# A change to a kernel

A Trainium2 kernel in raw Bass. Each change is traced through the code before it is run; then its result is given, and at the end why.

## The inputs

From the reference program:

~~~python
D_MODEL = 1024
BATCH = 1
SEQ = 256
DEPTH = 2
HEAD_DIM = 64
ROT_DIM = HEAD_DIM // 4
ROPE_THETA = 500000.0
EPS = 1e-6
Q_BLOCK = 128
A_HEADS = 4
IDX_HEADS = 8
IDX_DIM = 64
INDEX_TOPK = 256
B_HEADS = 4
MOBA_BLOCK = 256
MOBA_TOPK = 3
MOBA_Q_CHUNK = 16
C_HEADS = 4
C_VDIM = 2 * HEAD_DIM
D_FF = 2816
WIDTH_A = A_HEADS * HEAD_DIM
WIDTH_B = B_HEADS * HEAD_DIM
WIDTH_C = C_HEADS * C_VDIM
MIX_WIDTH = WIDTH_A + WIDTH_B + WIDTH_C
IN_SPLITS = (A_HEADS * HEAD_DIM, HEAD_DIM, HEAD_DIM, IDX_HEADS * IDX_DIM, IDX_DIM, IDX_HEADS,
             B_HEADS * HEAD_DIM, B_HEADS * HEAD_DIM, B_HEADS * HEAD_DIM,
             C_HEADS * 2 * HEAD_DIM, C_HEADS * 2 * HEAD_DIM, C_HEADS * C_VDIM,
             D_MODEL, D_MODEL, D_MODEL)
IN_WIDTH = sum(IN_SPLITS)
SSD_EXPAND = 2
SSD_D_INNER = SSD_EXPAND * D_MODEL
SSD_HEAD_DIM = 64
SSD_HEADS = SSD_D_INNER // SSD_HEAD_DIM
SSD_GROUPS = 4
SSD_HPG = SSD_HEADS // SSD_GROUPS
SSD_STATE = 128
SSD_CONV = 4
SSD_CHUNK = 128
def setup_inputs(seed=0):
    out = dict(first_inputs(seed))
    for name, value in second_inputs(seed + 1).items():
        if name != "x":
            out[name + "_2"] = value
    return out
def setup_inputs(seed=0):
    import zlib
    import numpy as np
    out = dict(_drawn_inputs(seed))
    spreads = {}
    factors = {'diff_subln_g': 3.215,
     'ln_ffn1_2': 5.673,
     'ln_mix_2': 3.231,
     'conv_b_2': 4.037,
     'ssd_norm_2': 19.364,
     'q_lora_norm_2': 8.0,
     'kv_lora_norm_2': 8.0,
     'q_norm_2': 8.0,
     'k_norm_2': 8.0,
     'ln_ffn2_2': 6.806,
     'd_skip_2': 8.0}
    for name, (base, spread) in spreads.items():
        noise = np.random.default_rng([zlib.crc32(name.encode()), seed]).standard_normal(out[name].shape)
        drawn = base * np.exp(spread * noise) if base else spread * noise
        out[name] = __import__('jax').numpy.asarray(drawn.astype(out[name].dtype))
    for name, factor in factors.items():
        out[name] = (out[name] * factor).astype(out[name].dtype)
    return out
~~~

## The kernel

This version passes the check below. Parts that the changes do not touch are left out, as marked.

~~~python
import concourse.bass as bass
from concourse import mybir
import numpy as np
import contextlib
F32 = mybir.dt.float32
F32R = mybir.dt.float32r
I32 = mybir.dt.int32
ALU = mybir.AluOpType
ACT = mybir.ActivationFunctionType
AX = mybir.AxisListType
T, DM, DF = 256, 1024, 2816
NP = DF // 256
NS, NR = 3, 3
# ... lines 14 to 19 left out
CUT = {0: 4, 1: 2}
# ... lines 21 to 37 stand in the diff
for _l in range(2):
    PHASES += [("ffn", _l, 2), ("mix2", _l, 0), ("ffn", _l, 3)]
# ... lines 40 to 52 left out
    def then_inc(self, sem, n):
        return self
class Lane:
# ... lines 56 to 59 left out
    def done(self, *name):
        self.n += 1
        if name:
            assert self.eng is not None or name not in self.names, name
            self.names[name] = self.n
        return self.sem, 1
    def also(self, *name):
        self.names[name] = self.n
    def last(self):
        return self.sem, self.n
    def wait_ge(self, sem, n):
        if self.held.get(id(sem), 0) < n:
            self.held[id(sem)] = n
            if self.eng is not None:
                self.eng.wait_ge(sem, n)
    def matmul(self, o, l, r, start, stop):
        return self.eng.matmul(o, l, r, start=start, stop=stop) if self.eng else Said()
    def transpose(self, o, v, ident):
        return self.eng.transpose(o, v, ident) if self.eng else Said()
    def activation(self, o, v, f, **kw):
        return self.eng.activation(o, v, f, **kw) if self.eng else Said()
    def tensor_tensor(self, o, a, b, op):
        return self.eng.tensor_tensor(o, a, b, op) if self.eng else Said()
    def tensor_scalar(self, o, a, s1, s2, op0, op1=None):
# ... lines 84 to 86 left out
    def stt(self, o, a, s, b, op0, op1):
        return self.eng.scalar_tensor_tensor(out=o, in0=a, scalar=s, in1=b, op0=op0, op1=op1) if self.eng else Said()
# ... lines 89 to 99 left out
    def max(self, o, v):
        return self.eng.max(o, v) if self.eng else Said()
    def match_replace(self, o, m, v, x):
        return self.eng.match_replace(o, m, v, x) if self.eng else Said()
    def dma_start(self, o, v):
        return self.eng.dma_start(o, v) if self.eng else Said()
class Task:
    def __init__(self, what, key, banks=(), bufs=()):
        self.what, self.key, self.banks, self.bufs = what, key, banks, bufs
class Steps:
    def __init__(self, n):
        self.before, self.after = [[] for _ in range(n)], [[] for _ in range(n)]
        self.asked = []
# ... lines 113 to 120 stand in the diff
                t.banks = tuple((n + i) % 4 for i in range(m))
                n += m
        return self
# ... lines 124 to 128 left out
FT_AT = (23, 1)
# ... lines 130 to 138 stand in the diff
    add(2, 1, "qi")
    add(3, 1, "tr", ("qi", 0), 1)
    add(3, 1, "tr", ("qi", 2), 1)
# ... lines 142 to 161 left out
    for kind, x, s, nm, tn, av in HEADS1:
        k = 1 if kind == "c" else 2
        pt = tuple((m + i) % 3 for i in range(k))
        before = [key for key, _ in had][-2:-1]
        last = [key for key, own in had if set(own) & set(pt)][-1:]
# ... lines 167 to 178 left out
    for h in range(4):
# ... lines 180 to 186 stand in the diff
    add(2, 0, "ev", "cq")
# ... lines 188 to 202 left out
    at = {}
    for s, (kind, j) in enumerate(mix2_tiles()):
# ... lines 205 to 251 left out
    for kind, j in MIX2:
# ... lines 253 to 256 left out
    last, n, out = {b: -1 for b in range(4, 8)}, 0, {}
    order = [("cq", 0), ("dkv", 0)]
    for kind, j in MIX2:
        order += [(kind, 2 * j), (kind, 2 * j + 1)] if kind == "ukv" else [(kind, j)]
    for key in order:
        if key[0] in ("xbc", "z"):
# ... lines 263 to 271 left out
def build(nc, I, consts, out, phases=PHASES):
# ... lines 273 to 276 left out
    def sb(name, shape, dt, off=None):
        size = (int(np.prod(shape[1:])) * mybir.dt.size(dt) + 31) // 32 * 32
        if off is None:
            off = where[0]
            where[0] += size
        return nc.alloc_sbuf_tensor_at(name, shape, dt, offset=1152 + off)
    PE, SC, VE, GP, SP = (Lane(sem(n)) for n in ("pe_done", "act_done", "dve_done", "pool_done", "sp_done"))
    known = {}
    def at(*name):
        return known[name] if known else (PE.sem, 1)
    ST = sb("ST", [128, NS, 2048], F32)
    WH = sb("WH", [128, NR, 2048], F32R)
    WL = sb("WL", [128, NR, 2048], F32R)
    XHL = sb("XHL", [128, 8, 2, T], F32R)
    XH, XL = XHL[:, :, 0, :], XHL[:, :, 1, :]
    X = sb("X", [128, 2, DM], F32)
    R2 = where[0]
    RH = sb("RH", [128, 16, T], F32R)
    RL = sb("RL", [128, 16, T], F32R)
    C = sb("C", [128, NCONST], F32)
    GC = sb("GC", [128, 4, 128], F32)
    RBC = sb("RBC", [128, T], F32)
    SM = sb("SM", [128, 320], F32)
# ... lines 300 to 302 left out
    ARENA = where[0]
    PS = ctx.enter_context(nc.psum_tensor("PS", [128, 8, 512], F32))
    def ar(name, shape, off, dt=F32):
        return sb(name, shape, dt, ARENA + off)
# ... lines 307 to 311 left out
    SS, SD, RR, RH2 = SM[:, 0:2], SM[:, 2:4], SM[:, 4:6], SM[:, 6:8]
    EPSC, HALFPI, SUBG, LE, GKQ = SM[:, 8:9], SM[:, 9:10], SM[:, 10:12], SM[:, 12:16], SM[:, 16:18]
    col = [18]
# ... lines 315 to 327 stand in the diff
    SQ = ar("SQ", [128, 2, 512], 32768)
    T1, T2 = ar("T1", [128, 2, 8, 16], 36864), ar("T2", [128, 2, 8, 16], 37888)
    QTA, KTA = ar("QTA", [128, 2, T], 38912), ar("KTA", [128, 1, T], 40960)
    QTB, KTB = ar("QTB", [128, 2, T], 41984), ar("KTB", [128, 2, T], 44032)
# ... lines 332 to 374 left out
    QKS, QKD, RQK, NRQ = small(32), small(32), small(32), small(16)
    SSM, RSC = small(2), small(2)
    assert col[0] <= 320
    plan, T0 = [], []
# ... lines 379 to 390 left out
        for what, i in FFN:
# ... lines 392 to 422 left out
        for kind, j in MIX2:
# ... lines 424 to 442 left out
    for kind, l, j in phases:
        T0.append(len(plan))
        if kind == "ffn":
            plan_ffn(l, j)
        elif kind == "mix1":
            plan_mix1(l)
# ... lines 449 to 457 stand in the diff
    s_st = [sem(f"st{i}_landed") for i in range(NS)]
    s_cut = {i: [sem(f"tile{i}_part{j}_landed") for j in range(n)] for i, n in CUT.items()}
    s_gain, s_x = sem("gains_landed"), [sem("x0_landed"), sem("x1_landed")]
    s_ident, s_const, s_out = sem("ident_landed"), sem("const_landed"), sem("out_stored")
# ... lines 462 to 464 left out
    landed, rounds = {}, [0] * NS
# ... lines 466 to 484 left out
    for gi, g in enumerate(groups):
# ... lines 486 to 490 left out
    NCONSTS = 16 * (1 + sum(len(g) for g in groups[1:]) + 8)
    def gcol(name, i=0):
        gi, r = rows[name]
        return GC[:, gi, r + i:r + i + 1]
    def gain(p, k):
        kind, l, j = phases[p]
# ... lines 497 to 504 left out
    OUT0 = {"mix1": 29, "mix2": 50}
# ... lines 506 to 508 left out
    TURNS = {"qi": (0, 0, 4, QTI), "ki": (1, 384, 1, KTI), "qa": (1, 0, 2, QTA), "ka": (1, 256, 1, KTA),
             "qb": (0, 0, 2, QTB), "kb": (0, 256, 2, KTB), "qc": (1, 0, 4, QTC), "kc": (0, 0, 4, KTC)}
    HEADS = {"misc": (1, 5, ((0, 4, 0), (4, 1, 1))), "qkb": (0, 8, ((0, 4, 2), (4, 4, 3))), "qc": (1, 8, ((0, 8, 4),)),
             "kc": (0, 8, ((0, 8, 5),))}
    GO = {"ffn": 33, "mix1": 33, "mix2": 54}
    def of(t):
        return slice(t * 128, (t + 1) * 128)
    def half(n):
        return slice(n * 512, (n + 1) * 512)
# ... lines 518 to 522 left out
    def x_left(p, own, h):
# ... lines 524 to 530 stand in the diff
            if b in freed:
                PE.wait_ge(*at(*freed[b]))
    def turn_x(e, p, own, h):
        src = X if not own else MG if phases[p][0] == "mix1" else M1
        for k in range(4 * h, 4 * h + 4):
            b = XBANKS[own][k]
            clear(b)
            for t in range(2):
                if own:
                    e.wait_ge(*at("m", p, t, k // 4))
                else:
                    x_ready(e, p, t, k // 4)
                m = e.transpose(PS[:, b, of(t)], src[:, t, k * 128:(k + 1) * 128], ident)
            m.then_inc(*e.done("xt", p, own, k))
            freed[b] = ("xl", p, own, k)
    def turn_gains(e, gi, b):
        clear(b)
        n = nrows[gi]
        e.transpose(PS[:, b, 0:n], ROWS[0:n, gi, :], ident[0:n, 0:n]).then_inc(*e.done("gt", gi))
        freed[b] = ("gc", gi)
    def r_row(e, p, b):
        clear(b)
        e.wait_ge(*at("rr", p))
        for t in range(2):
# ... lines 555 to 560 stand in the diff
            wh, wl = view(WH, tile), view(WL, tile)
# ... lines 562 to 589 stand in the diff
                if s == 0 and k == 3:
                    turn_x(e, p, "", 1)
                if tile in CUT:
                    e.wait_ge(*at("lo", tile, k * CUT[tile] // 8))
# ... lines 594 to 603 left out
    def wide(e, tile, hi, lo, ks, banks, first, last, cols, off=0):
        wh, wl = view(WH, tile), view(WL, tile)
# ... lines 606 to 612 left out
    def first_tile(e, p, banks, cols):
        for k in range(4):
# ... lines 615 to 617 left out
            wh, wl = view(WH, T0[p]), view(WL, T0[p])
# ... lines 619 to 624 left out
    def square_out(e, p, s):
        j = s - OUT0[phases[p][0]]
        h, n = j // 2, j % 2
        tile, banks = T0[p] + s, OBANKS[j % 2]
        wh, wl = view(WH, tile), view(WL, tile)
# ... lines 630 to 649 left out
    def tensor_qk(e, b, hh, qT, kT):
        r = slice(64 * hh, 64 * hh + 64)
        e.matmul(PS[:, b, 0:128], qT[r, 0:128], kT[r, 0:128], True, True)
        return e.matmul(PS[:, b, 128:384], qT[r, 128:256], kT[r, 0:256], True, True)
    def tensor_task1(e, p, w):
# ... lines 655 to 664 stand in the diff
            for c in range(c0, min(c0 + 2, n)):
# ... lines 666 to 668 left out
            m.then_inc(*e.done("tr", p, name, c0))
# ... lines 670 to 725 left out
            e.wait_ge(*at("lo", tile))
# ... lines 727 to 783 left out
        what, key, banks = w.what, w.key, w.banks
# ... lines 785 to 923 left out
            e.wait_ge(*at("lo", tile))
# ... lines 925 to 996 left out
    def tensor_program(e):
# ... lines 998 to 1002 left out
        for p, (kind, l, j) in enumerate(phases):
            if kind == "ffn":
                tensor_ffn(e, p)
            elif kind == "mix1":
# ... lines 1007 to 1009 left out
# ... lines 1010 to 1020 stand in the diff
        e.activation(WH[:, i, j * m:(j + 1) * m], ST[:, i, j * m:(j + 1) * m], ACT.Copy).then_inc(*e.done("hi", i, j))
    def gains_at(p):
        kind, l, j = phases[p]
        return rows["norm_g" if kind == "mix1" or kind == "ffn" and j < 2 else
                    "ln_mix" if kind == "mix2" else ("ln_ffn1", "ln_ffn2")[j - 2]][0]
    def split_x_hi(e, p, own, h):
# ... lines 1027 to 1030 left out
        for k in range(4 * h, 4 * h + 4):
            e.wait_ge(*at("xt", p, own, k))
            e.activation(XH[:, k, :], PS[:, XBANKS[own][k], 0:256], ACT.Copy,
                         scale=0.5 if own else gain(p, k)).then_inc(*e.done("xh", p, own, k))
    def rms(e, p):
        for t in range(2):
# ... lines 1037 to 1039 left out
            e.activation(JK[:, :], X[:, t, :], ACT.Square, accum_out=SS[:, t:t + 1]).then_inc(*e.done())
        e.wait_ge(*e.last())
        e.activation(SD, SS, ACT.Sqrt, bias=EPSC, scale=1.0 / DM).then_inc(*e.done("sd", p))
    def scalar_tables(e):
        e.wait_ge(*at("le"))
        e.activation(LE, LE, ACT.Exp).then_inc(*e.done("lexp"))
        for blk, (RC, RS, nf) in enumerate(((RC1, RS1, 8), (RC2, RS2, 32))):
# ... lines 1047 to 1078 stand in the diff
                    split_x_hi(e, p + 1, "", 0)
            else:
                weights_hi(e, t0 + s + 2)
# ... lines 1082 to 1093 stand in the diff
        if j == 0:
            split_x_hi(e, p, "o", 1)
        if j == 3 and p + 1 < len(phases):
            split_x_hi(e, p + 1, "", 0)
    def scalar_task1(e, p, w):
        what, key, banks = w.what, w.key, w.banks
# ... lines 1100 to 1114 left out
        elif what == "gate":
# ... lines 1116 to 1118 left out
            for t in range(2):
                e.activation(G3[:, key // 2, t, half(key % 2)], PS[:, b + t, :], ACT.Tanh,
                             scale=RH2[:, t:t + 1]).then_inc(*e.done("ev", p, key, t))
# ... lines 1122 to 1203 left out
        what, key, banks = w.what, w.key, w.banks
# ... lines 1205 to 1323 left out
        elif what in ("gate2", "gate1"):
# ... lines 1325 to 1391 left out
        for p, (kind, l, j) in enumerate(phases):
# ... lines 1393 to 1397 left out
                scalar_mix2(e, p)
# ... lines 1399 to 1407 stand in the diff
        c = slice(j * m, (j + 1) * m)
        e.wait_ge(*at("hi", i, j))
# ... lines 1410 to 1418 stand in the diff
            e.stt(XL[:, k, :], PS[:, XBANKS[own][k], 0:256], 0.5 if own else gain(p, k), XH[:, k, :].bitcast(F32),
                  ALU.mult, ALU.subtract).then_inc(*e.done("xl", p, own, k))
    def rms_end(e, p):
# ... lines 1422 to 1425 left out
        e.tensor_scalar(RH2, RR, 0.5, None, ALU.mult).then_inc(*e.done("rh2", p))
# ... lines 1427 to 1429 left out
        e.tensor_copy(RBC[:, :], PS[:, b, 0:256]).then_inc(*e.done("rbc", p))
    def gains_end(e, gi, b):
        e.wait_ge(*at("gt", gi))
        e.tensor_copy(GC[:, gi, 0:nrows[gi]], PS[:, b, 0:nrows[gi]]).then_inc(*e.done("gc", gi))
# ... lines 1434 to 1455 left out
    def vector_tables_end(e):
        e.wait_ge(*at("lexp"))
        for l in range(2):
            e.tensor_tensor(LNEG[:, l:l + 1], LE[:, 2 * l + 1:2 * l + 2], LE[:, 2 * l:2 * l + 1],
                            ALU.subtract).then_inc(*e.done())
        e.wait_ge(*e.last())
        for l in range(2):
            e.tensor_scalar(LNEG[:, l:l + 1], LNEG[:, l:l + 1], float(LAM0[l]), None, ALU.subtract).then_inc(*e.done("lam", l))
        for blk, (RC, RS, nf) in enumerate(((RC1, RS1, 8), (RC2, RS2, 32))):
            e.wait_ge(*at("cos", blk))
            e.tensor_scalar(RS[:, :, 0:nf], RS[:, :, nf:2 * nf], -1.0, None, ALU.mult).then_inc(*e.done())
# ... lines 1467 to 1526 stand in the diff
        h4 = U[u][:, :, 0:nh * 64].rearrange("p t (h d) -> p t h d", d=64)
        e.wait_ge(*at("hr", p, key))
        e.tensor_tensor(h4, h4, HR[:, 0:2 * nh].rearrange("p (t h) -> p t h", t=2).unsqueeze(3).to_broadcast([128, 2, nh, 64]),
                        ALU.mult).then_inc(*e.done("hmul", p, key))
        e.wait_ge(s_const, NCONSTS)
# ... lines 1532 to 1536 left out
    def rope1(e, p, u, h0, n):
# ... lines 1538 to 1540 left out
        e.wait_ge(*at("rope_tables", 0))
# ... lines 1542 to 1546 left out
        e.tensor_tensor(h4, a, b, ALU.add).then_inc(*e.done())
# ... lines 1548 to 1556 stand in the diff
                e.tensor_scalar(GC[:, 1 + i, 0:120], GC[:, 1 + i, 0:120], 0.5, None, ALU.mult).then_inc(*e.done())
                e.tensor_scalar(SUBG[:, i:i + 1], gcol("subln", i), float(1.0 - LAM0[i]), None, ALU.mult).then_inc(*e.done())
            e.also("gains")
        elif what == "ev":
            j, name = key
            b, cols = (4, 6)[j % 2] + 1, M1COLS[name]
            e.wait_ge(*at("tile", T0[p] + (1, 3, 5, 6, 8, 10, 12)[j]))
# ... lines 1564 to 1660 left out
        elif what == "ft":
            c = 4 + key
            e.wait_ge(*at("oh", p, c))
            e.stt(RL[:, c, :], PS[:, banks[0], 0:256], SUBG[:, l:l + 1], RH[:, c, :].bitcast(F32), ALU.mult,
                  ALU.subtract).then_inc(*e.done("ol", p, c))
# ... lines 1666 to 1676 stand in the diff
            residual(e, p, 0, 1, 2)
# ... lines 1678 to 1684 stand in the diff
                vector_tail(e, p, s)
                continue
            for w in MIX1S.before[s]:
                vector_task1(e, p, w)
            if s == 0:
# ... lines 1690 to 1696 stand in the diff
                vector_task1(e, p, w)
# ... lines 1698 to 1752 left out
        what, key, banks = w.what, w.key, w.banks
# ... lines 1754 to 1961 left out
    def vector_mix2(e, p):
        for s in range(54):
# ... lines 1964 to 1973 left out
            if s == 0:
# ... lines 1975 to 1981 stand in the diff
                vector_task2(e, p, w)
            if s in (45, 49):
                n = (s - 45) // 4
                for t in range(2):
                    v = G1[:, t, half(n)]
                    e.wait_ge(*at("tile", T0[p] + s))
                    e.wait_ge(*at("gate1", p, n, t))
                    e.stt(v, v, 1.0, PS[:, 4 + 2 * n + t, :], ALU.add, ALU.mult).then_inc(*e.done("g", p, t, n))
# ... lines 1990 to 1992 left out
    def vector_program(e):
# ... lines 1994 to 2000 left out
        for p, (kind, l, j) in enumerate(phases):
            if kind == "ffn":
                vector_ffn(e, p)
            elif kind == "mix1":
# ... lines 2005 to 2013 stand in the diff
            e.wait_ge(*at("ev", p, "qi", 1))
            rope1(e, p, 0, 0, 8)
            e.also("rope", p, "qi")
# ... lines 2017 to 2023 left out
        elif what == "hm":
            u, nh, _ = HEADS[key]
# ... lines 2026 to 2037 left out
    def pool_mix1(e, p):
        for s in range(33):
# ... lines 2040 to 2046 stand in the diff
            if s == 26:
                for n in range(2):
                    for t in range(2):
                        e.wait_ge(*at("g", p, 1, t, n))
                        e.tensor_tensor(MG[:, t, half(n)], MG[:, t, half(n)], G3[:, 1, t, half(n)],
                                        ALU.add).then_inc(*e.done("m1", p, t, n))
    def pool_task2(e, p, w):
        what, key = w.what, w.key
# ... lines 2055 to 2103 left out
        elif what == "gated":
# ... lines 2105 to 2111 left out
                e.tensor_tensor(SQS[:, :, :], SQS[:, :, :], SQT[:, :, :], ALU.add).then_inc(*e.done("sqs", p, key))
# ... lines 2113 to 2133 stand in the diff
                pool_mix2(e, p)
    def load_tile(e, i):
        k, cols, pieces = plan[i]
# ... lines 2137 to 2142 stand in the diff
    def load_part(e, i, j):
        k, cols, pieces = plan[i]
# ... lines 2145 to 2148 left out
    def load_x(e, n):
        e.dma_start(X[:, :, half(n)], I["x"][0].rearrange("(t p) c -> p t c", p=128)[:, :, half(n)]).then_inc(s_x[n], 16)
# ... lines 2151 to 2158 left out
        for gi in range(1, 4):
# ... lines 2160 to 2163 left out
        l, what = j // 4, j % 4
# ... lines 2165 to 2194 left out
    def sync_program(e):
# ... lines 2196 to 2205 left out
        for i in range(NS, NT):
            load_tile(e, i)
            for j in range(2 * (i - NS), 2 * (i - NS) + 2):
                if j < NCONSTS // 16:
# ... lines 2210 to 2225 stand in the diff
        lane.begin(None)
        program(lane)
    for lane, _ in programs:
        known.update({name: (lane.sem, n) for name, n in lane.names.items()})
    with ctx:
        with nc.Block() as block:
            @block.sync
            def _(e):
# ... lines 2234 to 2236 left out
            def _(e):
# ... lines 2238 to 2240 left out
            def _(e):
# ... lines 2242 to 2244 left out
            def _(e):
# ... lines 2246 to 2248 left out
            def _(e):
# ... lines 2250 to 2274 left out
~~~

## The check

Each version is built for the chip and then run in the instruction-level simulator with its race detector on. The run must end, and the outputs must be finite and agree with the reference within bounds. A version can fail by a data race, a semaphore race, a deadlock, NaN or inf, wrong values, a read of memory that it has not written, or a refusal by the build. The simulator fills memory that was never written with NaN and refuses most reads of bytes that still belong to an earlier tile.

## Change 1, to the kernel above

~~~diff
--- before.py
+++ after.py
@@ -21,17 +21,18 @@
 PIECES = {"ident": (0, 128), "cmask": (128, 384), "tri": (512, 128), "sel": (640, 32), "inv1": (672, 8),
           "inv2": (680, 32), "ones": (712, 128)}
 NCONST = 840
-FFN = [("g", 0), ("u", 0), ("g", 1), ("u", 1)]
-for _i in range(2, NP):
-    FFN += [("g", _i), ("u", _i), ("d", _i - 2)]
-FFN += [("d", NP - 2), ("d", NP - 1)]
+FFN = [(_w, _i) for _i in range(NP) for _w in ("g", "u")] + [("d", _i) for _i in range(NP)]
 UP_AT = {i: FFN.index(("u", i)) for i in range(NP)}
 GATE_AT = {i: FFN.index(("g", i)) for i in range(NP)}
+DOWN = 2 * NP
+HIDDEN_AT = [max(UP_AT[i] + 1, 3) for i in range(NP - 1)] + [UP_AT[NP - 1] + 2]
+PRODUCTS = (("m1", 0, "q", 1, 0), ("m2", 2, "q", 3, 1), ("m3", 6, "q", 2, 3), ("m6", 5, "t", 2, 6), ("m5", 3, "t", 0, 4),
+            ("m7", 4, "t", 1, 5), ("m4", 1, "t", 3, 2))
+MBANK = {_n: _b for _n, _, _, _, _b in PRODUCTS}
 MIX2 = [("xbc", 0), ("uq", 0), ("gate2", 0), ("uq", 1), ("uq", 2), ("ukv", 0), ("uq", 3), ("ukv", 1), ("xbc", 1),
         ("xbc", 2), ("gate2", 1), ("xbc", 3), ("xbc", 4), ("xbc", 5), ("xbc", 6), ("xbc", 7), ("xbc", 8), ("xbc", 9),
         ("xbc", 10), ("xbc", 11), ("mla", 0), ("mla", 1), ("z", 0), ("z", 1), ("z", 2), ("gate1", 0), ("z", 3),
         ("gate1", 1), ("z", 4), ("z", 5), ("z", 6), ("z", 7)]
-FFN_POOL, MIX1_POOL, MIX2_POOL = (), (), ()
 PHASES = []
 for _l in range(2):
     PHASES += [("ffn", _l, 0), ("mix1", _l, 0), ("ffn", _l, 1)]
@@ -113,8 +114,7 @@
     def add(self, step, where, what, key=None, nbanks=0, bufs=()):
         t = Task(what, key, nbanks, bufs)
         (self.before if where == 0 else self.after)[step].append(t)
-    def close(self):
-        n = 0
+    def close(self, n=0):
         for s in range(len(self.before)):
             for t in self.before[s] + self.after[s]:
                 m = t.banks
@@ -130,9 +130,6 @@
 def mix1_steps():
     S = Steps(33)
     add = S.add
-    add(0, 0, "setup", 1, 1)
-    add(0, 1, "setup", 2, 1)
-    add(1, 0, "setup", 3, 1)
     add(1, 1, "gains")
     for j, (s, name) in enumerate(((2, "qi"), (4, "misc"), (6, "qkb"), (7, "vb"), (9, "qc"), (11, "kc"), (13, "vc"))):
         add(s, 0, "ev", (j, name))
@@ -180,7 +177,7 @@
         add(*FT_AT, "ft", h, 1)
     for j in range(6):
         add(15 + 2 * j, 0, "gate", j)
-    return S.close()
+    return S.close(3)
 def mix2_steps():
     S = Steps(54)
     add = S.add
@@ -315,13 +312,20 @@
     def small(n):
         col[0] += n
         return SM[:, col[0] - n:col[0]]
-    ROWS, LP, LQ = ar("ROWS", [128, 4, 128], 0), ar("LP", [128, 2, 4, 64], 20480), ar("LQ", [128, 4, 64], 24576)
-    POS, POF = ar("POS", [128, 4], 28672, I32), ar("POF", [128, 4], 28704)
-    ANG = [ar("ANG0", [128, 3, 2, 8], 28736), ar("ANG1", [128, 3, 2, 32], 28992)]
-    GS, US = ar("GS", [128, 2, 2, T], 2048), ar("US", [128, 2, 2, T], 2048 + 4096)
-    GB, UB = ar("GB", [128, 2, T], 32768), ar("UB", [128, 2, T], 32768 + 2048)
-    HB = RH[:, :, :].rearrange("p (a b) t -> p a b t", b=2)
-    HL = RL[:, :, :].rearrange("p (a b) t -> p a b t", b=2)
+    ROWS, LP, LQ = ar("ROWS", [128, 4, 128], 0), ar("LP", [128, 2, 4, 64], 8192), ar("LQ", [128, 4, 64], 10240)
+    POS, POF = ar("POS", [128, 4], 11264, I32), ar("POF", [128, 4], 11296)
+    ANG = [ar("ANG0", [128, 3, 2, 8], 11328), ar("ANG1", [128, 3, 2, 32], 11520)]
+    GS = [ar(f"GS{i}", [128, 2, T], a)[:, :, :] for i, a in enumerate((79872, 18432))]
+    EB = ar("EB", [128, 2, T], 81920)
+    HPLACE = [R2 + 3584 * (8 - i) if i < 9 else ARENA + 32768 + 3584 * (10 - i) for i in range(NP)]
+    H8 = [sb(f"H8_{i}", [128, 1024], F32, a)[:, :] for i, a in enumerate(HPLACE)]
+    HL = [sb(f"HL{i}", [128, 1024], F32R, a)[:, 128:] for i, a in enumerate(HPLACE)]
+    HH = [ar(f"HH{i}", [128, 896], 40448 + 3584 * i, F32R)[:, :] for i in range(NP)]
+    TS = [ar(f"TS{i}", [128, 2048], 8192 * i)[:, :] for i in range(3)]
+    TL = [ar(f"TL{i}", [128, 2048], 8192 * i, F32R)[:, :] for i in range(3)]
+    TH = [ar("TH0", [128, 2048], 24576, F32R)[:, :]]
+    TH += [XHL[:, 4 * i:4 * i + 4].rearrange("p k a t -> p (k a t)") for i in range(2)]
+    UM = TS[2][:, 0:512]
     G3 = ar("G3", [128, 3, 2, DM], 0)
     U = [ar("U0", [128, 2, 512], 24576)[:, :, :], ar("U1", [128, 2, 512], 28672)[:, :, :]]
     MG = ar("MG", [128, 2, DM], 24576)
@@ -449,9 +453,7 @@
         else:
             plan_mix2(l)
     NT = len(plan)
-    POOLED = set()
-    for p, (kind, l, j) in enumerate(phases):
-        POOLED |= {T0[p] + s for s in {"ffn": FFN_POOL, "mix1": MIX1_POOL, "mix2": MIX2_POOL}[kind]}
+    SUMMED = {T0[p] + DOWN + i: (p, i) for p, (kind, _, _) in enumerate(phases) if kind == "ffn" for i in range(NP)}
     def view(W, i):
         k, cols, _ = plan[i]
         return W[:, i % NR, 0:k * cols].rearrange("p (k c) -> p k c", c=cols)
@@ -524,7 +526,7 @@
         if own:
             return T0[p] + {"mix1": 24, "mix2": 41}[phases[p][0]]
         kind = phases[p - 1][0]
-        return T0[p - 1] + (UP_AT[NP - 1] if kind == "ffn" else OUT0[kind] + 1 + 2 * h)
+        return T0[p - 1] + (DOWN + NP - 1 if kind == "ffn" else OUT0[kind] + 1 + 2 * h)
     freed = {}
     def clear(*banks):
         for b in banks:
@@ -555,6 +557,21 @@
             m = e.matmul(PS[:, b, of(t)], RR[:, t:t + 1].to_broadcast([128, 128]), ident, True, True)
         m.then_inc(*e.done("rrow", p))
         freed[b] = ("rbc", p)
+    def tensor_product(e, p, i, name, a, kind, c, b):
+        tile = T0[p] + DOWN + i
+        c = slice(c * 512, (c + 1) * 512)
+        if kind == "q":
+            wh, wl = WH[:, tile % NR, c], WL[:, tile % NR, c]
+        else:
+            wh, wl = TH[i % 3][:, c], TL[i % 3][:, c]
+            e.wait_ge(*at("tl", p, i))
+        e.wait_ge(*at("hl", p, i))
+        if i == 0:
+            clear(b)
+        fh, fl = HH[i][:, of(a)], HL[i][:, of(a)]
+        e.matmul(PS[:, b, :], fh, wh, i == 0, False)
+        e.matmul(PS[:, b, :], fh, wl, False, False)
+        return e.matmul(PS[:, b, :], fl, wh, False, i == NP - 1)
     def tensor_ffn(e, p):
         for s, (what, i) in enumerate(FFN):
             tile = T0[p] + s
@@ -562,28 +579,28 @@
             if tile not in CUT:
                 e.wait_ge(*at("lo", tile))
             if what == "d":
-                last = i == NP - 1
-                e.wait_ge(*at("hl", p, i))
-                for n in range(2):
-                    for t in range(2):
-                        b = 2 * n + t
-                        if i == 0:
-                            clear(b)
-                        for k in range(2):
-                            fh, fl = HB[:, i % 4, k, of(t)], HL[:, i % 4, k, of(t)]
-                            e.matmul(PS[:, b, :], fh, wh[:, k, half(n)], i == 0 and k == 0, False)
-                            e.matmul(PS[:, b, :], fh, wl[:, k, half(n)], False, False)
-                            m = e.matmul(PS[:, b, :], fl, wh[:, k, half(n)], False, last and k == 1)
-                        if last:
-                            m.then_inc(*e.done("o", p, t, n))
-                            freed[b] = ("x", p, t, n)
-                        elif n * t:
-                            m.then_inc(*e.done("tile", tile))
-                        if last and n == 1 and t == 0 and p + 1 < len(phases):
-                            turn_x(e, p + 1, "", 0)
-                if last:
-                    e.also("tile", tile)
+                if i < NP - 2:
+                    for name, a, kind, c, b in PRODUCTS:
+                        m = tensor_product(e, p, i, name, a, kind, c, b)
+                    m.then_inc(*e.done("tile", tile))
+                elif i == NP - 2:
+                    e.wait_ge(*at("lo", tile + 1))
+                    for name, a, kind, c, b in PRODUCTS:
+                        for j in (i, i + 1):
+                            m = tensor_product(e, p, j, name, a, kind, c, b)
+                        m.then_inc(*e.done(name, p))
+                        if name == "m3":
+                            e.also("tile", tile)
+                            e.also("tile", tile + 1)
+                    freed.update({0: ("um", p), 1: ("x", p, 1, 1), 2: ("x", p, 0, 1), 3: ("x3", p), 4: ("x", p, 1, 0),
+                                  5: ("x7", p), 6: ("um", p)})
+                    if p + 1 < len(phases):
+                        turn_x(e, p + 1, "", 0)
                 continue
+            if p == 0 and s == 18:
+                e.wait_ge(s_const, NCONSTS)
+                for gi in range(1, 4):
+                    turn_gains(e, gi, gi - 1)
             b = 4 + 2 * (what == "u")
             clear(b, b + 1)
             for k in range(8):
@@ -655,10 +672,7 @@
         what, key, banks = w.what, w.key, w.banks
         first = p == 1
         clear(*banks)
-        if what == "setup" and first:
-            e.wait_ge(s_const, NCONSTS)
-            turn_gains(e, key, banks[0])
-        elif what == "tr":
+        if what == "tr":
             name, c0 = key
             u, a, n, _ = TURNS[name]
             e.wait_ge(*at("rope", p, name))
@@ -1010,11 +1024,11 @@
     def weights_hi(e, i):
         if i >= NT:
             return
-        n = plan[i][0] * plan[i][1]
+        a, n = 512 if i in SUMMED else 0, plan[i][0] * plan[i][1]
         if i >= NR:
             e.wait_ge(*at("tile", i - NR))
         e.wait_ge(*landed[i])
-        e.activation(WH[:, i % NR, 0:n], ST[:, i % NS, 0:n], ACT.Copy).then_inc(*e.done("hi", i))
+        e.activation(WH[:, i % NR, a:n], ST[:, i % NS, a:n], ACT.Copy).then_inc(*e.done("hi", i))
     def weights_hi_part(e, i, j):
         m = plan[i][0] * plan[i][1] // CUT[i]
         e.wait_ge(s_cut[i][j], 16)
@@ -1047,32 +1061,43 @@
             e.wait_ge(*at("angle", blk))
             e.activation(RS[:, :, nf:2 * nf], ANG[blk][:, 0], ACT.Sin).then_inc(*e.done("sin", blk))
             e.activation(RC[:, :, 0:nf], ANG[blk][:, 2], ACT.Sin, scale=-1.0, bias=HALFPI).then_inc(*e.done("cos", blk))
+    def sums_hi(e, p, i):
+        e.wait_ge(*at("ts", p, i))
+        if i in (1, 2):
+            e.wait_ge(*at("tile", T0[p] + UP_AT[NP - 1]))
+        elif i > 2:
+            e.wait_ge(*at("tile", T0[p] + DOWN + i - 3))
+        e.activation(TH[i % 3], TS[i % 3], ACT.Copy).then_inc(*e.done("th", p, i))
+    def hidden_hi(e, p, i):
+        e.wait_ge(*at("s4", p, i))
+        e.activation(HH[i], H8[i][:, 128:], ACT.Copy).then_inc(*e.done("hh", p, i))
     def scalar_ffn(e, p):
         t0 = T0[p]
         for s in range(len(FFN)):
             for i in range(NP):
-                if s == max(UP_AT[i] + 2, 4):
-                    e.wait_ge(*at("m", p, i))
-                    if i >= 4:
-                        e.wait_ge(*at("tile", t0 + FFN.index(("d", i - 4))))
-                    e.activation(HB[:, i % 4], US[:, i % 2], ACT.Copy).then_inc(*e.done("hh", p, i))
-            for i in range(NP):
                 if s == UP_AT[i] + 1:
                     e.wait_ge(*at("tile", t0 + UP_AT[i]))
-                    if i:
-                        e.wait_ge(*at("us", p, i - 1))
-                    e.activation(UB[:, :, :], PS[:, 6:8, 256:512], ACT.Copy).then_inc(*e.done("ub", p, i))
+                    e.wait_ge(*at("gs", p, i))
+                    e.activation(EB[:, :, :], PS[:, 6:8, 256:512], ACT.Copy).then_inc(*e.done("ub", p, i))
                 if s == GATE_AT[i] + 1:
                     e.wait_ge(*at("tile", t0 + GATE_AT[i]))
                     if i:
-                        e.wait_ge(*at("gs", p, i - 1))
-                    e.activation(GB[:, :, :], PS[:, 4:6, 256:512], ACT.Copy).then_inc(*e.done("gb", p, i))
+                        e.wait_ge(*at("us", p, i - 1))
+                    e.activation(EB[:, :, :], PS[:, 4:6, 256:512], ACT.Copy).then_inc(*e.done("gb", p, i))
             if s == 0 and p == 0:
                 split_x_hi(e, p, "", 1)
                 for j in range(CUT[1]):
                     weights_hi_part(e, 1, j)
                 weights_hi(e, 2)
                 rms(e, p)
+            elif s == DOWN:
+                sums_hi(e, p, 1)
+                weights_hi(e, t0 + s + 2)
+            elif s == len(FFN) - 2:
+                weights_hi(e, t0 + s + 2)
+                e.wait_ge(*at("m1", p))
+                e.wait_ge(*at("tile", t0 + DOWN + NP - 3))
+                e.activation(UM, PS[:, MBANK["m1"], :], ACT.Copy, scale=0.5).then_inc(*e.done("uv", p))
             elif s == len(FFN) - 1:
                 weights_hi(e, t0 + s + 2)
                 if p + 1 < len(phases):
@@ -1082,12 +1107,18 @@
                 if s == 0:
                     split_x_hi(e, p, "", 1)
                     rms(e, p)
-            if p == 0 and s == 24:
+            if s == DOWN - 2:
+                sums_hi(e, p, 0)
+            if p == 0 and s == 17:
                 scalar_tables(e)
             for i in range(NP):
                 if s == max(UP_AT[i] + 1, 3):
                     e.wait_ge(*at("gg", p, i))
-                    e.activation(GS[:, i % 2], GS[:, i % 2], ACT.Silu).then_inc(*e.done("silu", p, i))
+                    e.activation(GS[i % 2], GS[i % 2], ACT.Silu).then_inc(*e.done("silu", p, i))
+                if s == HIDDEN_AT[i] + 2:
+                    hidden_hi(e, p, i)
+            if DOWN <= s < len(FFN) - 2:
+                sums_hi(e, p, s + 2 - DOWN)
     def scalar_tail(e, p, s):
         j = s - OUT0[phases[p][0]]
         weights_hi(e, T0[p] + s + 2)
@@ -1399,9 +1430,9 @@
     def weights_lo(e, i):
         if i >= NT:
             return
-        n = plan[i][0] * plan[i][1]
+        a, n = 512 if i in SUMMED else 0, plan[i][0] * plan[i][1]
         e.wait_ge(*at("hi", i))
-        e.tensor_tensor(WL[:, i % NR, 0:n], ST[:, i % NS, 0:n], WH[:, i % NR, 0:n].bitcast(F32),
+        e.tensor_tensor(WL[:, i % NR, a:n], ST[:, i % NS, a:n], WH[:, i % NR, a:n].bitcast(F32),
                         ALU.subtract).then_inc(*e.done("lo", i))
     def weights_lo_part(e, i, j):
         m = plan[i][0] * plan[i][1] // CUT[i]
@@ -1410,9 +1441,6 @@
         e.tensor_tensor(WL[:, i, c], ST[:, i, c], WH[:, i, c].bitcast(F32), ALU.subtract).then_inc(*e.done("lo", i, j))
         if j == CUT[i] - 1:
             e.also("lo", i)
-    def vector_lo(e, i):
-        if i not in POOLED:
-            weights_lo(e, i)
     def split_x_lo(e, p, own, h):
         for k in range(4 * h, 4 * h + 4):
             e.wait_ge(*at("xh", p, own, k))
@@ -1467,60 +1495,91 @@
             e.tensor_copy(RC[:, :, nf:2 * nf], RC[:, :, 0:nf]).then_inc(*e.done("rope_tables", blk))
     def residual(e, p, t, n, b):
         e.wait_ge(*at("o", p, t, n))
-        if phases[p][0] == "ffn":
-            e.stt(X[:, t, half(n)], PS[:, b, :], RH2[:, t:t + 1], X[:, t, half(n)], ALU.mult,
-                  ALU.add).then_inc(*e.done("x", p, t, n))
-        else:
-            e.tensor_tensor(X[:, t, half(n)], PS[:, b, :], X[:, t, half(n)], ALU.add).then_inc(*e.done("x", p, t, n))
+        e.tensor_tensor(X[:, t, half(n)], PS[:, b, :], X[:, t, half(n)], ALU.add).then_inc(*e.done("x", p, t, n))
+    def sums_lo(e, p, i):
+        e.wait_ge(*at("th", p, i))
+        e.tensor_tensor(TL[i % 3], TS[i % 3], TH[i % 3].bitcast(F32), ALU.subtract).then_inc(*e.done("tl", p, i))
+    def hidden_lo(e, p, i):
+        e.wait_ge(*at("hh", p, i))
+        e.tensor_tensor(HL[i], H8[i][:, 128:], HH[i].bitcast(F32), ALU.subtract).then_inc(*e.done("hl", p, i))
+    def add_product(e, p, name, t, n, f, *done):
+        e.wait_ge(*at(name, p))
+        x = X[:, t, half(n)]
+        e.stt(x, PS[:, MBANK[name], :], f, x, ALU.mult, ALU.add).then_inc(*e.done(*done))
+    def add_um(e, p, t, n):
+        x = X[:, t, half(n)]
+        e.tensor_tensor(x, x, UM, ALU.add).then_inc(*e.done("xu", p, t, n))
     def vector_ffn(e, p):
         t0 = T0[p]
         for s in range(len(FFN)):
-            if s == len(FFN) - 1:
-                residual(e, p, 0, 0, 0)
-                residual(e, p, 1, 0, 1)
-                residual(e, p, 0, 1, 2)
-                if p + 1 < len(phases):
-                    split_x_lo(e, p + 1, "", 0)
-                residual(e, p, 1, 1, 3)
-                vector_lo(e, t0 + s + 2)
-                continue
             for i in range(NP):
-                if s == max(UP_AT[i] + 2, 4):
-                    e.wait_ge(*at("hh", p, i))
-                    e.tensor_tensor(HL[:, i % 4], US[:, i % 2], HB[:, i % 4].bitcast(F32),
-                                    ALU.subtract).then_inc(*e.done("hl", p, i))
-            for i in range(NP):
-                if s == max(UP_AT[i] + 1, 3):
-                    e.wait_ge(*e.last())
-                    e.tensor_tensor(GS[:, i % 2], GS[:, i % 2], RBC[:, :].unsqueeze(1).to_broadcast([128, 2, T]),
-                                    ALU.mult).then_inc(*e.done("gg", p, i))
                 if s == UP_AT[i] + 1:
                     e.wait_ge(*at("ub", p, i))
-                    e.wait_ge(*e.last())
-                    e.tensor_tensor(US[:, i % 2], PS[:, 6:8, 0:256], UB[:, :, :], ALU.add).then_inc(*e.done("us", p, i))
+                    e.tensor_tensor(H8[i][:, 0:512], PS[:, 6:8, 0:256], EB[:, :, :], ALU.add).then_inc(*e.done("us", p, i))
+                if s == max(UP_AT[i] + 1, 3):
+                    e.wait_ge(*at("rbc", p))
+                    e.wait_ge(*at("gs", p, i))
+                    e.tensor_tensor(GS[i % 2], GS[i % 2], RBC[:, :].unsqueeze(1).to_broadcast([128, 2, T]),
+                                    ALU.mult).then_inc(*e.done("gg", p, i))
                 if s == GATE_AT[i] + 1:
                     e.wait_ge(*at("gb", p, i))
                     e.wait_ge(*e.last())
-                    e.tensor_tensor(GS[:, i % 2], PS[:, 4:6, 0:256], GB[:, :, :], ALU.add).then_inc(*e.done("gs", p, i))
+                    e.tensor_tensor(GS[i % 2], PS[:, 4:6, 0:256], EB[:, :, :], ALU.add).then_inc(*e.done("gs", p, i))
             if s == 0:
                 split_x_lo(e, p, "", 1)
             if s == 0 and p == 0:
                 for j in range(CUT[1]):
                     weights_lo_part(e, 1, j)
-            vector_lo(e, t0 + s + 2)
+            if s == len(FFN) - 2:
+                add_product(e, p, "m1", 1, 1, 0.5, "x1", p)
+            if s == DOWN:
+                sums_lo(e, p, 1)
+            if s < len(FFN) - 1:
+                weights_lo(e, t0 + s + 2)
+            if s == DOWN - 2:
+                sums_lo(e, p, 0)
             if s == 1:
                 rms_end(e, p)
             if s == 2:
                 row_end(e, p, 3)
             for i in range(NP):
-                if s == max(UP_AT[i] + 1, 3):
+                if s == HIDDEN_AT[i]:
                     e.wait_ge(*at("silu", p, i))
-                    e.wait_ge(*e.last())
-                    e.tensor_tensor(US[:, i % 2], GS[:, i % 2], US[:, i % 2], ALU.mult).then_inc(*e.done("m", p, i))
-            if p == 0 and s == 22:
+                    e.wait_ge(*at("un", p, i))
+                    e.tensor_tensor(H8[i][:, 0:512], GS[i % 2], H8[i][:, 0:512], ALU.mult).then_inc(*e.done("m", p, i))
+                if s == HIDDEN_AT[i] + 2:
+                    hidden_lo(e, p, i)
+            if DOWN <= s < len(FFN) - 2:
+                sums_lo(e, p, s + 2 - DOWN)
+            if p == 0 and s == 16:
                 vector_tables(e)
-            if p == 0 and s == 26:
+            if p == 0 and s == 18:
+                for gi in range(1, 4):
+                    gains_end(e, gi, gi - 1)
                 vector_tables_end(e)
+            if s == len(FFN) - 1:
+                e.wait_ge(*at("x1", p))
+                add_product(e, p, "m2", 1, 1, 0.5, "x", p, 1, 1)
+                add_product(e, p, "m3", 1, 0, 0.5, "x3", p)
+                e.wait_ge(*at("uv", p))
+                e.wait_ge(*at("m6", p))
+                e.stt(UM, PS[:, MBANK["m6"], :], 0.5, UM, ALU.mult, ALU.add).then_inc(*e.done("um", p))
+                e.wait_ge(*e.last())
+                add_um(e, p, 1, 0)
+                add_um(e, p, 0, 0)
+                e.wait_ge(*at("xu", p, 1, 0))
+                add_product(e, p, "m5", 1, 0, -0.5, "x", p, 1, 0)
+                e.wait_ge(*at("xu", p, 0, 0))
+                add_product(e, p, "m5", 0, 0, -0.5, "x5", p)
+                e.wait_ge(*e.last())
+                add_product(e, p, "m7", 0, 0, 0.5, "x", p, 0, 0)
+                e.wait_ge(*at("xu", p, 0, 1))
+                add_product(e, p, "m7", 0, 1, 0.5, "x7", p)
+                if p + 1 < len(phases):
+                    split_x_lo(e, p + 1, "", 0)
+                e.wait_ge(*at("x7", p))
+                add_product(e, p, "m4", 0, 1, -0.5, "x", p, 0, 1)
+                weights_lo(e, t0 + s + 2)
     def head_muls(e, p, key):
         u, nh, gains = HEADS[key]
         l = phases[p][1]
@@ -1548,9 +1607,7 @@
     def vector_task1(e, p, w):
         what, key, banks = w.what, w.key, w.banks
         l = phases[p][1]
-        if what == "setup" and p == 1:
-            gains_end(e, key, banks[0])
-        elif what == "gains" and p == 1:
+        if what == "gains" and p == 1:
             e.wait_ge(*e.last())
             for i in range(2):
                 e.tensor_tensor(GKQ[:, i:i + 1], GC[:, 1 + i, 126:127], GC[:, 1 + i, 127:128], ALU.mult).then_inc(*e.done())
@@ -1666,11 +1723,11 @@
     def vector_tail(e, p, s):
         j = s - OUT0[phases[p][0]]
         if j < 2:
-            vector_lo(e, T0[p] + s + 2)
+            weights_lo(e, T0[p] + s + 2)
             if j == 0:
                 split_x_lo(e, p, "o", 1)
         elif j == 2:
-            vector_lo(e, T0[p] + s + 2)
+            weights_lo(e, T0[p] + s + 2)
             residual(e, p, 0, 0, 4)
             residual(e, p, 1, 0, 5)
         else:
@@ -1678,7 +1735,7 @@
             if p + 1 < len(phases):
                 split_x_lo(e, p + 1, "", 0)
             residual(e, p, 1, 1, 3)
-            vector_lo(e, T0[p] + s + 2)
+            weights_lo(e, T0[p] + s + 2)
     def vector_mix1(e, p):
         for s in range(33):
             if s >= 29:
@@ -1690,7 +1747,7 @@
                 split_x_lo(e, p, "", 1)
             if s == 28:
                 split_x_lo(e, p, "o", 0)
-            vector_lo(e, T0[p] + s + 2)
+            weights_lo(e, T0[p] + s + 2)
             if s == 1:
                 rms_end(e, p)
             for w in MIX1S.after[s]:
@@ -1975,7 +2032,7 @@
                 split_x_lo(e, p, "", 1)
             if s == 47:
                 split_x_lo(e, p, "o", 0)
-            vector_lo(e, T0[p] + s + 2)
+            weights_lo(e, T0[p] + s + 2)
             if s == 1:
                 rms_end(e, p)
             for w in MIX2S.after[s]:
@@ -2005,9 +2062,6 @@
                 vector_mix1(e, p)
             else:
                 vector_mix2(e, p)
-    def pool_lo(e, i):
-        if i in POOLED:
-            weights_lo(e, i)
     def pool_task1(e, p, w):
         what, key = w.what, w.key
         if what == "qi":
@@ -2040,7 +2094,6 @@
             for w in MIX1S.before[s]:
                 if w.what != "hm":
                     pool_task1(e, p, w)
-            pool_lo(e, T0[p] + s + 2)
             for w in MIX1S.before[s] + MIX1S.after[s]:
                 if w.what == "hm" or w in MIX1S.after[s]:
                     pool_task1(e, p, w)
@@ -2113,21 +2166,69 @@
             else:
                 e.also("sqs", p, key)
     def pool_mix2(e, p):
-        e.wait_ge(*at("x", p - 1, 1, 1))
+        e.wait_ge(*at("x", p - 1, 0, 1))
         for q in range(2):
             e.memset(CB[:, q, :, 0:3], 0.0).then_inc(*e.done())
         e.also("pad", p)
         for s in range(54):
             for w in MIX2S.before[s]:
                 pool_task2(e, p, w)
-            pool_lo(e, T0[p] + s + 2)
             for w in MIX2S.after[s]:
                 pool_task2(e, p, w)
+    def pool_ffn(e, p):
+        t0 = T0[p]
+        for s in range(len(FFN)):
+            for i in range(NP - 1):
+                if s == HIDDEN_AT[i]:
+                    scale_up(e, p, i)
+                if s == HIDDEN_AT[i] + 1:
+                    pair_sums(e, p, i)
+            if DOWN - 2 <= s < len(FFN) - 2:
+                tile_sums(e, p, s + 2 - DOWN)
+            if s == DOWN:
+                scale_up(e, p, NP - 1)
+            if s == HIDDEN_AT[NP - 1]:
+                pair_sums(e, p, NP - 1)
+        e.wait_ge(*at("um", p))
+        add_um(e, p, 0, 1)
+    def scale_up(e, p, i):
+        h = H8[i][:, 0:512].rearrange("p (k t) -> p k t", k=2)
+        e.wait_ge(*at("us", p, i))
+        e.wait_ge(*at("rbc", p))
+        e.tensor_tensor(h, h, RBC[:, :].unsqueeze(1).to_broadcast([128, 2, T]), ALU.mult).then_inc(*e.done("un", p, i))
+    def pair_sums(e, p, i):
+        a21, a11, a22, a12, s1, s3, s2, s4 = (H8[i][:, of(j)] for j in range(8))
+        e.wait_ge(*at("m", p, i))
+        e.tensor_tensor(s1, a21, a22, ALU.add).then_inc(*e.done("s1", p, i))
+        e.tensor_tensor(s3, a11, a21, ALU.subtract).then_inc(*e.done())
+        e.wait_ge(*at("s1", p, i))
+        e.tensor_tensor(s2, s1, a11, ALU.subtract).then_inc(*e.done("s2", p, i))
+        e.wait_ge(*at("s2", p, i))
+        e.tensor_tensor(s4, a12, s2, ALU.subtract).then_inc(*e.done("s4", p, i))
+    def tile_sums(e, p, i):
+        tile = T0[p] + DOWN + i
+        q = [ST[:, tile % NS, j * 512:(j + 1) * 512] for j in range(4)]
+        t1, t2, t4 = TS[i % 3][:, 0:512], TS[i % 3][:, 1024:1536], TS[i % 3][:, 1536:2048]
+        e.wait_ge(*landed[tile])
+        if i > 2:
+            e.wait_ge(*at("tile", tile - 3))
+        elif i == 2:
+            e.wait_ge(*at("m", p, NP - 2))
+        elif p == 0:
+            e.wait_ge(*at("gt", 3))
+            e.wait_ge(*at("cos", 1))
+            e.wait_ge(*at("rope_tables", 1))
+        e.tensor_tensor(TS[i % 3][:, 0:1024].rearrange("p (a c) -> p a c", a=2),
+                        ST[:, tile % NS, 512:1536].rearrange("p (a c) -> p a c", a=2),
+                        q[0].unsqueeze(1).to_broadcast([128, 2, 512]), ALU.subtract).then_inc(*e.done("t1", p, i))
+        e.wait_ge(*at("t1", p, i))
+        e.tensor_tensor(t2, q[2], t1, ALU.add).then_inc(*e.done("t2", p, i))
+        e.wait_ge(*at("t2", p, i))
+        e.tensor_tensor(t4, t2, q[3], ALU.subtract).then_inc(*e.done("ts", p, i))
     def pool_program(e):
         for p, (kind, l, j) in enumerate(phases):
             if kind == "ffn":
-                for s in range(len(FFN)):
-                    pool_lo(e, T0[p] + s + 2)
+                pool_ffn(e, p)
             elif kind == "mix1":
                 pool_mix1(e, p)
             else:
@@ -2137,6 +2238,8 @@
         o = ST[:, i % NS, 0:k * cols].rearrange("p (k c) -> p k c", c=cols)
         if i >= NS:
             e.wait_ge(*at("lo", i - NS))
+            if i - NS in SUMMED:
+                e.wait_ge(*at("ts", *SUMMED[i - NS]))
         for w, c0 in pieces:
             n = w.shape[1]
             e.dma_start(o[:, :, c0:c0 + n], w.rearrange("(k p) c -> p k c", p=128)).then_inc(s_st[i % NS], 16)
@@ -2210,16 +2313,15 @@
                     load_const(e, j)
             for p, (kind, l, _) in enumerate(phases):
                 if kind == "mix2" and i == T0[p] + 4:
-                    e.wait_ge(*at("x", p - 1, 1, 1))
+                    e.wait_ge(*at("x", p - 1, 0, 1))
                     load_params(e, l)
                 for n in range(8):
                     if kind == "mix2" and i == T0[p] + (30, 30, 35, 35, 36, 37, 40, 42)[n]:
                         load_decay(e, p, l, n)
         p = len(phases) - 1
-        for n in range(2):
-            for t in range(2):
-                e.wait_ge(*at("x", p, t, n))
-                e.dma_start(out[0, of(t), half(n)], X[:, t, half(n)]).then_inc(s_out, 16)
+        for t, n in ((1, 1), (1, 0), (0, 0), (0, 1)):
+            e.wait_ge(*at("x", p, t, n))
+            e.dma_start(out[0, of(t), half(n)], X[:, t, half(n)]).then_inc(s_out, 16)
         e.wait_ge(s_out, 64)
     programs = ((SP, sync_program), (SC, scalar_program), (VE, vector_program), (GP, pool_program), (PE, tensor_program))
     for lane, program in programs:
~~~

### Trace

1. Hunks in order.
 - FFN order becomes 22 gate/up tiles, then 11 down tiles (DOWN = 22, length 33). HIDDEN_AT and PRODUCTS are new, and the POOL lists go.
 - `close(n)` and `S.close(3)` stand in for three removed setup tasks.
 - Arena: ROWS, LP, LQ, POS and ANG move. New are GS, EB, H8, HL, HH, TS, TL, TH and UM.
 - SUMMED replaces POOLED.
 - PE: `tensor_product` uses banks 0,1,3,6,4,5,2. The gains transposes move to s == 18 of phase 0.
 - ACT and DVE: tiles in SUMMED are split from column 512. `sums_hi/lo`, `hidden_hi/lo` and the UM combination are new, and residual loses RH2.
 - Pool: `pool_ffn`, `scale_up`, `pair_sums`, `tile_sums`.
 - SP: `load_tile` also waits `ts`, and the waits on the last x and the store order change.

2. Is the algebra right? H8 columns 0:512 are (k0,t0),(k0,t1),(k1,t0),(k1,t1), named a21,a11,a22,a12. Row 1 is therefore t=1. Quarters are q0=(k0,n0), q1=(k0,n1), q2=(k1,n0), q3=(k1,n1). With B11=q1, B12=q0, B21=q3, B22=q2, Winograd needs T1=q0-q1, T2=q2+q1-q0, T3=q2-q0, T4=T2-q3. `tile_sums` makes TS = [q1-q0, q2-q0, q2+q1-q0, that-q3], so only T1 is negated. HH drops a21, so its indices 0..6 are a11,a22,a12,s1,s3,s2,s4. m1=a11·q1, m2=a12·q3, m3=s4·q2, m6=s2·T2, m5=-s1·T1, m7=s3·T3, m4=a22·T4.

3. Outputs. (1,1)=m1+m2. (1,0)=m1+m6-m5+m3. (0,0)=m1+m6-m5+m7. (0,1)=m1+m6+m7-m4. The `add_product` calls give these signs, and UM holds 0.5(m1+m6). The old RH2 factor was 0.5·r; r now enters through `scale_up` by RBC, and 0.5 stays. The products read q1, q2, q3 only, so skipping columns 0:512 of WH/WL leaves nothing unwritten that is read.

4. Space and overlaps. H8_i spans 4096 bytes at stride 3584. i=0 sits at R2+28672 and ends at R2+32768, the end of RL. The last 512 bytes of H8_i (s4) lie on a21 of H8_{i-1}. s4 of i is written on Pool after `pair_sums` of i-1, whose a21 readers s1 and s3 come before the awaited s2. HL starts at column 128, so it keeps clear. H8_10 and H8_9 fill 32768..40448, HH fills 40448..79872, GS0 79872..81920, EB 81920..83968. The printed buffers total 138784+1152, plus 83968 = 223904 bytes, below 224 KiB (229376). The tables in the omitted lines 300-302 are not printed, so the exact total cannot be formed.

5. TS[2] (16384..24576) contains GS[1] (18432). Is GS[1] live when sums begin? i == 2 waits `at("m", p, NP - 2)`, the last odd hidden tile, i=9. Tile 10 uses GS[0]. In phase 0 TS[0] covers ROWS and TS[1] covers LP, LQ, POS, ANG up to 12288; both cases wait gt 3, cos 1 and rope_tables 1.

6. TH[1] and TH[2] are XHL. `sums_hi` for 1 and 2 waits the last up tile, after which no x operand is read. At the end "tile" 32 is named at m3, before m7 and m4 read TH[1]. The next `split_x_hi` also waits `("xt", ...)`, a PE transpose issued after m4. The Trainium skill states that matmuls complete in program order, which covers that reader.

7. Is there a cycle about DOWN?
 - Pool 20: un 9, ts 0. Tile 22 loads after lo 19.
 - SC/VE 20: hi/lo 22, th/tl 0.
 - Pool 21: pair sums 9 after m 9 (VE 20), ts 1.
 - Pool 22: ts 2, then un 10 from us 10 (VE 22).
 - PE 22 needs tl 0, hl 0, lo 22, gs 10, us 10: all available without Pool 23.
 - Pool 23: ts 3 needs tile 22 and landed 25 (lo 22, ts 0), then pair sums 10 need m 10, issued on VE 23 before `sums_lo` 3.
 - Middle, s=27: sums 7 wait tile DOWN+4, already possible.
 - Last, s=30: ts 10 waits DOWN+7, hi 32 waits tile 29; then PE 31 gets lo 32. No cycle.

8. Constants at phase 0. PE s=18 and probably the VE tables at s=16 wait for NCONSTS. VE 16 has issued lo 18, so SP reaches tile 21 and constants 0..37. The count is 9 plus the entries of groups 1 to 3, in omitted lines. Nothing printed shows more than 38.

9. EB is shared by both copies: ub waits gs i, gb waits us i-1, us waits ub. `gg` waits gs, m waits silu and un. For i=0, gg, silu and m are at s=3, after row_end at s=2. i=1 sits at 4, with `gs(1)` at 3 after gb 1.

10. X updates. (1,1): x1, waited, then m2. (1,0): m3, wait last, um, wait xu, m5. (0,0): um, wait, m5, wait last, m7. (0,1): Pool adds UM, VE waits xu 0 1, m7, waits x7, m4. No two engines touch one half unordered. UM sits in TS[2]; its ACT write waits tile DOWN+8, the last TL[2] reader.

11. Bank 4 is freed at x 1 0, yet x5 reads it next. Ahead of its next use by PE stands `turn_x`, whose t=0 transpose needs x 0 0, later than x5 on the same DVE counter; `x_ready` is omitted, but X[:,0,half 0] must be complete by then. Banks 0 and 6 free at um, which follows uv and x1. Bank 5 frees at x7.

12. Bank 0 after m1: VE `add_product(... "m1" ...)` and ACT `e.activation(UM, PS[:, MBANK["m1"], :]...)` both wait only for m1. Nothing orders the two reads. The Trainium skill, on PSUM bank collisions, counts ACT and DVE reads of one bank × quadrant as a hardware error. As data accesses they are read against read with no writer, so the values have no order dependence. Whether the simulator's detector reports two reads is not shown. This is the main open risk.

13. x 1 1 is now first in an ffn and x 0 1 last. The two "all x done" waits, in `pool_mix2` and before `load_params`, moved to x 0 1. In rms, t=0 comes first, so its wait on x 0 1 would cover row 1. ST reuse waits lo and ts, so Pool's read of q0 and its wait on the landed semaphore are both ahead of the reload. WH slots: tile 34 goes into the slot of 31, after m3, the last q product.

14. Weighing: algebra, aliases and the wait graph close. The riskiest new access for data is s4 over the neighbour's a21, closed by Pool's `e.wait_ge(*at("s2", p, i))`. The remaining doubt is the unordered pair of bank 0 reads, then the omitted constant count. The forecast is a pass.

Verdict before the run: it passes the check (chance of passing: 69 in 100).

### Result

The version failed with a data race.

~~~text
PsumBankConflict: PSUM bank conflict (core 0): Activation READ(PS) and the earlier DVE READ(PS) both use PSUM bank 0, partitions 0-31, and nothing orders them: the earlier instruction is DVE instruction #150 and engine Activation is only synchronized with DVE instructions through #148.
Prior Instruction I-5268 : DVE TensorScalarPtr wait:S[pe_done]>=45 out=[dt.float32@X_53_set+1536:[[2048, 128], [1, 512]]] in=[dt.float32@PS_set:[[4096, 128], [1, 512]], 0.5, dt.float32@X_53_set+1536:[[2048, 128], [1, 512]]] op0=AluOpType.mult reverse0=False op1=AluOpType.add reverse1=False apply_transpose=False is_tensor_scalar_addr=False is_scalar_tensor_tensor=True is_tensor_tensor_scan=False negate_second_output=False  update:S[dve_done]++1
Current Instruction I-1542 : ACT Activation wait:S[pe_done]>=45 out=[dt.float32@TS2_111_set:[[2048, 128], [1, 512]]] in=[dt.float32@PS_set:[[4096, 128], [1, 512]], 0, 0.5, 0] func=ActivationFunctionType.Copy  update:S[act_done]++1
~~~

## Trying a fix

Step 12 found it: bank 0, DVE #150 (product m1 into X) against ACT's UM copy, both waiting only `pe_done` >= 45; ACT is synchronized through DVE #148. ACT must also await `x1`: DVE runs that read before anything needing `uv`, so no cycle forms.

~~~diff
--- before.py
+++ after.py
@@ -1097,4 +1097,5 @@
                 weights_hi(e, t0 + s + 2)
                 e.wait_ge(*at("m1", p))
+                e.wait_ge(*at("x1", p))
                 e.wait_ge(*at("tile", t0 + DOWN + NP - 3))
                 e.activation(UM, PS[:, MBANK["m1"], :], ACT.Copy, scale=0.5).then_inc(*e.done("uv", p))
~~~

The `x1` increment sits on the DVE instruction that reads bank 0, so ACT's read comes after it, and `um`, which frees bank 0, still follows `uv`. DVE needs only hi 33 next, which ACT issues before this wait, so no deadlock appears. No space or name is added. A fault hidden by this one in the UM tail, the bank hand-over to `turn_x` or the later phases remains the main risk. Chance of passing: 77 in 100.

The patched version passed the check.

The run confirms that the added wait orders ACT's copy behind `x1` without a deadlock; the patched version was not run on a chip. The patch cures the fault and gives up only the overlap of the two bank 0 reads. One order is not given by bank 4's own entry: `freed` releases bank 4 at `("x", p, 1, 0)`, before the `x5` product reads it, so that order rests on other waits, such as `clear(b, b + 1)`, which waits for bank 5's `x7` too.

## Why change 1 failed

The Trainium skill's PSUM page gives the rule: two engines on one bank and quadrant must be ordered, two reads included. On a chip it reports overlapping ScalarE and VectorE reads raising the error on 20 of 20 executes, mostly with wrong data; whether these two overlap in time was not run. Before the change, `residual` on DVE alone read each finished down product.

The trace in hindsight. Step 12 found the exact pair and named it the main open risk, but also discounted it. It cited the hardware error for two reads, then argued "read against read with no writer, so the values have no order dependence" and left the detector's behaviour open. The page that it cites says that colliding readers mostly get wrong data, so the values can depend on the order. The printed waits, with no wait on DVE's read in ACT's branch, were enough for a forecast of failure.

Step 14 then called s4 over the neighbour's a21 the riskiest access for data, although step 12 had left a certain unordered pair standing. Step 10 checked only the halves of X and the UM buffer for sharing between engines, so its result said nothing about the bank that feeds them. The byte sum in step 4 (138784 + 1152 + 83968 = 223904) recounts correctly. Step 1 is wrong that `ROWS` moves, since its offset is 0 before and after, and that `GS` and `HL` are new, since both names stood in the code before with other places; neither slip bears on the failure.

To carry over. When a change makes two of TensorE, ScalarE and VectorE access one PSUM bank in the same quadrant, at whatever bytes, check that one access is ordered after the other. Two reads conflict as well, and a shared wait on the producing matmul does not order them.
